# A change to a kernel

A Trainium2 kernel in Tile. Each change is traced through the code before it is run; then its result is given, and at the end why.

## The inputs

From the reference program:

~~~python
D_MODEL = 1024
BATCH = 1
SEQ = 128
DEPTH = 1
DEC_BATCH = 1
DEC_SEQ = 512
PAST_LEN = 128
F32 = jnp.float32
GRID_W = 64
DA_HEADS = 4
DA_HEAD_DIM = 64
DA_WIDTH = DA_HEADS * 2 * DA_HEAD_DIM
ROPE_PAIRS_PER_AXIS = DA_HEAD_DIM // 4
ROPE_BASE = 10000.0
Q_BLOCK = 128
RW_HEADS = 8
RW_HEAD_DIM = 64
RW_WIDTH = RW_HEADS * RW_HEAD_DIM
DECAY_LORA = 64
AAA_LORA = 64
GATE_LORA = 128
RW_COLS = 3 * RW_WIDTH + DECAY_LORA + AAA_LORA + GATE_LORA
RW_LNX_EPS = 64e-5
N_IN = 3 * DA_WIDTH + RW_COLS + 2 * D_MODEL
D_FF = 2816
CONV_W = 3
LN_EPS = 1e-5
ALPHA = (2.0 * DEPTH) ** 0.25
BETA = (8.0 * DEPTH) ** -0.25
kernel_name = 'hybrid_diffattn_birwkv7_prefix_dit_step'
_drawn_inputs = setup_inputs
def setup_inputs(seed: int = 0) -> dict:
    key = jax.random.key(seed)
    ks = iter(jax.random.split(key, 48))
    def nrm(shape, scale):
        return scale * jax.random.normal(next(ks), shape, F32)
    L = DEPTH
    D = D_MODEL
    return {
        'x_prompt': nrm((BATCH, SEQ, D), 1.0),
        'x_sample': nrm((DEC_BATCH, DEC_SEQ, D), 1.0),
        'cache_k': nrm((DEC_BATCH, L, PAST_LEN, DA_HEADS, 2, DA_HEAD_DIM), 1.0),
        'cache_v': nrm((DEC_BATCH, L, PAST_LEN, DA_HEADS, 2 * DA_HEAD_DIM), 1.0),
        'state_rwkv': nrm((DEC_BATCH, L, 2, RW_HEADS, RW_HEAD_DIM, RW_HEAD_DIM), 0.1),
        'c': nrm((DEC_BATCH, D), 1.0),
        'c_ctx': nrm((D,), 1.0),
        'w_ada': nrm((L, D, 6 * D), D ** -0.5),
        'b_ada': nrm((L, 6 * D), 0.02),
        'w_in': nrm((L, D, N_IN), D ** -0.5),
        'rw_mu': jax.random.uniform(next(ks), (L, 2, RW_COLS), F32, 0.0, 0.5),
        'rw_w0': nrm((L, 2, RW_WIDTH), 0.5),
        'rw_w_up': nrm((L, 2, DECAY_LORA, RW_WIDTH), 0.5 * DECAY_LORA ** -0.5),
        'rw_a0': nrm((L, 2, RW_WIDTH), 0.3),
        'rw_a_up': nrm((L, 2, AAA_LORA, RW_WIDTH), AAA_LORA ** -0.5),
        'rw_g_up': nrm((L, GATE_LORA, RW_WIDTH), GATE_LORA ** -0.5),
        'rw_k_k': 0.85 + nrm((L, RW_WIDTH), 0.05),
        'rw_k_a': 1.0 + nrm((L, RW_WIDTH), 0.05),
        'rw_r_k': nrm((L, RW_HEADS, RW_HEAD_DIM), 0.1),
        'rw_lnx_g': 1.0 + nrm((L, RW_WIDTH), 0.05),
        'rw_lnx_b': nrm((L, RW_WIDTH), 0.02),
        'da_lambda': nrm((L, 4, DA_HEAD_DIM), 0.1),
        'da_subln_g': 1.0 + nrm((L, 2 * DA_HEAD_DIM), 0.05),
        'w_o_attn': nrm((L, DA_WIDTH, D), DA_WIDTH ** -0.5),
        'w_o_rwkv': nrm((L, RW_WIDTH, D), RW_WIDTH ** -0.5),
        'w_out': nrm((L, D, D), BETA * D ** -0.5),
        'ln1_g': 1.0 + nrm((L, D), 0.05),
        'ln1_b': nrm((L, D), 0.02),
        'w_up': nrm((L, D, 2 * D_FF), D ** -0.5),
        'conv_w': nrm((L, CONV_W, D_FF), CONV_W ** -0.5),
        'conv_b': nrm((L, D_FF), 0.02),
        'w_down': nrm((L, D_FF, D), BETA * D_FF ** -0.5),
        'ln2_g': 1.0 + nrm((L, D), 0.05),
        'ln2_b': nrm((L, D), 0.02),
    }
def setup_inputs(seed=0):
    import zlib
    import numpy as np
    out = dict(_drawn_inputs(seed))
    spreads = {}
    factors = {'state_rwkv': 8.0,
     'rw_lnx_g': 8.0,
     'rw_lnx_b': 48.707,
     'da_lambda': 2.856,
     'da_subln_g': 8.0,
     'ln1_b': 2.996,
     'conv_b': 8.0,
     'ln2_b': 2.844}
    for name, (base, spread) in spreads.items():
        noise = np.random.default_rng([zlib.crc32(name.encode()), seed]).standard_normal(out[name].shape)
        drawn = base * np.exp(spread * noise) if base else spread * noise
        out[name] = __import__('jax').numpy.asarray(drawn.astype(out[name].dtype))
    for name, factor in factors.items():
        out[name] = (out[name] * factor).astype(out[name].dtype)
    return out
~~~

## The kernel

This version passes the check below. Parts that the changes do not touch are left out, as marked.

~~~python
import math
from contextlib import ExitStack
import numpy as np
import concourse.bass as bass
import concourse.tile as tile
from concourse import mybir
from concourse.masks import make_identity
from concourse._compat import with_exitstack
F32 = mybir.dt.float32
F32R = mybir.dt.float32r
AF = mybir.ActivationFunctionType
ALU = mybir.AluOpType
AX = mybir.AxisListType
PSUM = bass.MemoryType.PSUM
P = 128
TP, TS, T = 128, 512, 640
D = 1024
KB = D // P
DFF = 2816
NJ = DFF // P
ALPHA = 2.0 ** 0.25
LN_EPS = 1e-5
LNX_EPS = 64e-5
LAM_INIT = 0.8 - 0.6 * math.exp(-0.3 * 0)
HALF = T // 2
NCH = 10
CH = 64
FH = 1
QSB = 3
PINL = 0
LATE = (0, 0, 0, 0)
HJ, HR = 99, 6
TA = 0
FILLS = (1, 5, 0, 3, 5)
GROUPS = (5, 5, 5, 7)
XQ, XB, SB, GB = (), 2, 4, 7
ULO = ()
EX = (2, 5)
USM = (0, 1, 2, 3)
GLP = 0
FP = 0
UPB = 1
RXA = 1
TJS = 5
BD = ((1,1),(2,1),(3,1),(4,0),(4,1))
KV = ()
KS = ()
MQ = 0
PRE = 'gvggg'
RNB = ((0, 5),)
ADB = 8
AD = (0, 4, 8, 12, 16, 18, 18, 18, 18)
EVA = (1,2,3)
EVZ = (1, 3)
TP_ = (2,)
TPZ = (2,)
LOP = (0,3)
LOZ = (2,3)
EH = math.exp(-0.5)
@with_exitstack
def tile_layer(ctx, tc, x_prompt, x_sample, cache_k, cache_v, state_rwkv, c, c_ctx, w_ada, b_ada, w_in,
# ... lines 62 to 66 left out
    def chain(prev, bi):
        if prev is not None:
            tc.add_manual_dep(bi.ins, prev.ins.name,
                              mybir.DependencyInfo(mybir.DependencyClass.NoSync, mybir.DependencyReason.DATA),
                              reason="psum group order")
        return bi
    const = ctx.enter_context(tc.tile_pool(name="const", bufs=1))
    wpool = ctx.enter_context(tc.tile_pool(name="wpool", bufs=2))
    psD = ctx.enter_context(tc.tile_pool(name="psD", bufs=2, space=PSUM))
    ident = const.tile([P, P], F32, name="ident")
    make_identity(nc, ident)
    mhalf = const.tile([P, 1], F32, name="mhalf")
# ... lines 79 to 85 left out
    def flat(ap):
        while len(ap.shape) > 1:
            names = " ".join(f"d{i}" for i in range(len(ap.shape)))
            ap = ap.rearrange(f"{names} -> ({names})")
        return ap
    vT = const.tile([P, 288], F32, name="vT")
    def load_vecs(lst, base, pool, queue, **kw):
        tl = pool.tile([P, P], F32, name=f"vrow{base}", **kw)
        r = 0
        for name, ap, n in lst:
            queue.dma_start(out=tl[r:r + n, :], in_=flat(ap).rearrange("(a p) -> a p", p=P))
            vcol[name] = base + r
            r += n
        return tl, r, base
    def turn_vecs(tl, r, base, pool, **kw):
        ps = pool.tile([P, 512], F32, name="ps_v", **kw)
        nc.tensor.transpose(out=ps[:, 0:r], in_=tl[0:r, :], identity=ident[0:r, 0:r])
        nc.vector.tensor_copy(out=vT[:, base:base + r], in_=ps[:, 0:r])
    def vec(name, k=0, n=1):
        return vT[:, vcol[name] + k:vcol[name] + k + n]
    s32 = const.tile([P, KB, 32], F32, name="s32")
    sil = const.tile([P, 2 * KB], F32, name="sil")
    modT = const.tile([P, 48, 2], F32, name="modT")
    mod_dram = tc.dram_tile([2, 6 * D], F32, name="mod_dram")
    def ada_steps(c0, n, load, ps, small):
# ... lines 111 to 113 left out
        def step(kb):
            wa = load(w_ada[kb * P:(kb + 1) * P, c0:c0 + n])
            if bank[0] is None:
                bank[0] = psD.tile([P, 512], F32, name="ps_d")
            elif callable(bank[0]):
                bank[0] = bank[0]()
            ps = bank[0]
            for j in range(4):
                prev[0] = chain(prev[0], nc.tensor.matmul(ps[32 * j:32 * j + 32, 0:wd], s32[:, kb, :], wa[:, j * wd:(j + 1) * wd],
                                start=kb == 0, stop=kb == KB - 1))
        def finish():
            bias, adas, ps = small("ada_b"), small("adas"), bank[0]
            nc.gpsimd.memset(bias, 0.0)
            for v in range(2):
                nc.scalar.dma_start(out=bias[v::32, 0:wd], in_=b_ada[c0:c0 + n].rearrange("(j n) -> j n", n=wd))
            nc.vector.tensor_tensor(out=adas[:, 0:wd], in0=ps[:, 0:wd], in1=bias[:, 0:wd], op=ALU.add)
            for v in range(2):
                (nc.gpsimd if MQ == 1 and n == 512 else nc.sync if MQ == 2 and n == 512 else nc.scalar).dma_start(out=mod_dram[v, c0:c0 + n].rearrange("(j n) -> j n", n=wd), in_=adas[v::32, 0:wd])
            ps2 = psD.tile([P, 512], F32, name="ps_d")
            nj = wd // P
            for jj in range(nj):
                nc.tensor.transpose(out=ps2[:, jj * P:(jj + 1) * P], in_=adas[:, jj * P:(jj + 1) * P], identity=ident)
            nc.vector.tensor_copy(
                out=modT[:, c0 // P:(c0 + n) // P, :].rearrange("p (j jj) v -> p j jj v", j=4),
                in_=ps2[:, 0:wd].rearrange("p (jj j r) -> p j jj r", jj=nj, j=4)[:, :, :, 0:2])
        return [lambda kb=kb: step(kb) for kb in range(KB)] + [finish]
    def ada_pool(pool, n, bufs):
        def load(src):
            wa = pool.tile([P, n], F32, name="wa", tag="wa", bufs=bufs)
            nc.sync.dma_start(out=wa, in_=src)
            return wa
        return load, lambda nm: pool.tile([P, 512], F32, name=nm, tag=nm, bufs=1)
    def mod(vec_i, kb, v):
        return modT[:, vec_i * 8 + kb, v:v + 1]
    SLAB = 4
    pin = tc.keep_in_program_order
    def load_w(src, kb, ncol=P, lo_eng=None, pin=lambda i: i):
        slabs = []
        for s0 in range(0, kb, SLAB):
            n = min(SLAB, kb - s0)
            ws = wpool.tile([P, n, ncol], F32, name="ws", tag="ws", bufs=3)
            pin(nc.sync.dma_start(out=ws, in_=src[s0 * P:(s0 + n) * P, :].rearrange("(k p) n -> p k n", p=P)))
            wh = wpool.tile([P, n, ncol], F32R, name="wh", tag="wh", bufs=3)
            wl = wpool.tile([P, n, ncol], F32R, name="wl", tag="wl", bufs=3)
            nc.scalar.copy(out=wh, in_=ws)
            (lo_eng or nc.gpsimd).tensor_tensor(out=wl, in0=ws, in1=wh.bitcast(F32), op=ALU.subtract)
            slabs.append((s0, n, wh, wl))
        return slabs
    def dense(slabs, kb, xh, xl, evac, extra=0, new=None):
        pss = [None, None]
        for s0, n, wh, wl in slabs:
            for hf in range(2):
                sl = slice(hf * (HALF + extra), extra + (hf + 1) * HALF)
                if s0 == 0:
                    pss[hf] = new() if new else psD.tile([P, 512], F32, name="ps_d")
# ... lines 169 to 176 left out
    def split(hi, lo, src, lo_eng=None):
        nc.scalar.copy(out=hi, in_=src)
        (lo_eng or nc.vector).tensor_tensor(out=lo, in0=src, in1=hi.bitcast(F32), op=ALU.subtract)
# ... lines 180 to 182 left out
    dv = const.tile([P, 14 + 8 + 8 + 4 + 4 + 4 + 1], F32, name="dv")
# ... lines 184 to 189 left out
    hpool = h_ctx.enter_context(tc.tile_pool(name="hpool", bufs=1, side="right"))
    hh = hpool.tile([P, KB, 2 + T], F32R, name="hh")
    hl = hpool.tile([P, KB, 2 + T], F32R, name="hl")
    def project_in(w, evac, scale=1.0, new=None):
        def ev(hf, pd):
            if hf == 0:
                ev.bs = const.tile([P, 2], F32, name="bs", tag="bs", bufs=2)
                nc.vector.tensor_scalar(out=ev.bs, in0=pd[:, 0:2], scalar1=scale, scalar2=None, op0=ALU.mult)
                evac(slice(0, TP), pd[:, 2:2 + TP], ev.bs[:, 0:1])
                evac(slice(TP, HALF), pd[:, 2 + TP:2 + HALF], ev.bs[:, 1:2])
            else:
                evac(slice(HALF, T), pd, ev.bs[:, 1:2])
        dense(w, KB, hh, hl, ev, 2, new)
    W_RW = 1536
    psR = mixin.enter_context(tc.tile_pool(name="psR", bufs=1, space=PSUM))
    def bank(pool, tag, bufs=1):
        return pool.tile([P, 512], F32, name="ps_" + tag, tag=tag, bufs=bufs)
    cb = mixin.enter_context(tc.tile_pool(name="cb", bufs=1))
    mk = cb.tile([P, 2, P], F32, name="mk")
    nc.sync.dma_start(out=mk, in_=masks.rearrange("d p n -> p d n"))
    bl = cb.tile([P, 2, P], F32, name="bl")
    nc.sync.dma_start(out=bl, in_=blocks.rearrange("d p n -> p d n"))
    bones, cmat = bl[:, 0, :], bl[:, 1, :]
    scm = cb.tile([P, NCH, 65], mybir.dt.bfloat16, name="scm")
    nc.gpsimd.memset(scm, 1.0)
    nc.gpsimd.memset(scm[:, :, 0:1], 0.0)
    raw = [cb.tile([P, 644], F32, name=f"raw{i}") for i in range(2)]
    for rt in raw:
        nc.gpsimd.memset(rt, 0.0)
    lw, xw, xa = (cb.tile([P, T], F32R, name=n_) for n_ in ("lw", "xw", "xa"))
    sg = cb.tile([P, T], F32, name="sg")
    with tc.tile_pool(name="start", bufs=1) as sp, tc.tile_pool(name="psS", bufs=2, space=PSUM) as psS:
        xts = [sp.tile([P, 5, 256], F32, name=f"xt{q}") for q in range(4)]
        wst = [sp.tile([P, SLAB, P], F32, name=f"wst{q}") for q in range(4)]
        shb = sp.tile([P, 512], F32, name="shb")
        sh = sp.tile([P, KB, 32], F32, name="sh")
        shh, shl = (sp.tile([P, KB, 32], F32R, name=n_) for n_ in ("shh", "shl"))
        v0 = load_vecs(vecs0, 256, sp, nc.scalar)
        wfh, wfl = (sp.tile([P, KB, 4, P], F32R, name=n_) for n_ in ("wfh", "wfl"))
        wab = [sp.tile([P, KB, 256], F32, name=f"wa{q}") for q in range(6)]
        def load_first(b, blk):
            for s0 in (0, SLAB):
                ws = wst[2 * (b % 2) + s0 // SLAB]
                nc.sync.dma_start(out=ws, in_=w_in[s0 * P:(s0 + SLAB) * P, W_RW + blk * P:W_RW + (blk + 1) * P].rearrange("(k p) n -> p k n", p=P))
                split(wfh[:, s0:s0 + SLAB, b, :], wfl[:, s0:s0 + SLAB, b, :], ws, nc.gpsimd)
        def load_ada1(y, q):
            wa = wab[q] if y else wab[(q + 4) % 6]
            nc.sync.dma_start(out=wa, in_=w_ada[:, D * y + 256 * q:D * y + 256 * q + 256].rearrange("(k p) n -> p k n", p=P))
            return wa
        def ada1(ps, was, turned, dst, bias):
# ... lines 240 to 247 left out
            adas = sp.tile([P, n * P], F32, name="adas", tag=f"adas{n}", bufs=2 if n == 1 else 1)
# ... lines 249 to 256 left out
        def first_dense(b, pss, kbs):
            for hf in range(2):
                sl = slice(2 + hf * HALF, 2 + (hf + 1) * HALF)
                for kb in kbs:
                    for z, (w, x) in enumerate(((wfh, hh), (wfh, hl), (wfl, hh))):
                        nc.tensor.matmul(pss[hf][:, 0:HALF], w[:, kb, b, :], x[:, kb, sl], start=kb == 0 and z == 0, stop=kb == KB - 1 and z == 2)
# ... lines 263 to 272 left out
        pss = [[psD.tile([P, 512], F32, name="ps_d") for _ in range(2)], [bank(psR, "m", 2) for _ in range(2)]]
        for q in range(4):
# ... lines 275 to 278 left out
            ps = psS.tile([P, 512], F32, name="ps_ada", tag="ada")
# ... lines 280 to 299 left out
        ps, ps2 = (psS.tile([P, 512], F32, name="ps_ada", tag="ada") for _ in range(2))
# ... lines 301 to 305 left out
        ps = psS.tile([P, 512], F32, name="ps_ada", tag="ada")
# ... lines 307 to 312 left out
        ps = psS.tile([P, 512], F32, name="ps_ada", tag="ada")
        for b in range(4):
            nc.tensor.transpose(out=ps[:, b * 32:(b + 1) * 32], in_=shb[0:32, b * P:(b + 1) * P], identity=ident[0:32, 0:32])
        bias0 = cb.tile([P, 4, 2], F32, name="bias0")
# ... lines 317 to 330 left out
        firsts = [[psD.tile([P, 512], F32, name="ps_d") for _ in range(2)], [bank(psR, "m", 2) for _ in range(2)]]
# ... lines 332 to 334 left out
    def token_shift(blk, out, pool, first=None, new=None):
        rt = raw[nraw[0] % 2]
        nraw[0] += 1
        def evac(cols, pd, bias):
            o = 1 if cols.start == 0 else 3
            nc.scalar.activation(out=rt[:, o + cols.start:o + cols.stop], in_=pd, func=AF.Identity, bias=bias)
# ... lines 341 to 346 left out
        tmp = pool.tile([P, 650], F32, name="shtmp", tag="f", bufs=FB)[:, 0:642]
# ... lines 348 to 352 left out
    psX = mixin.enter_context(tc.tile_pool(name="psX", bufs=2, space=PSUM))
    nx = [0]
    def newx():
        nx[0] += 1
        return None if len(fills) <= sum(LATE) or nx[0] % 2 == 0 else lambda: psX.tile([P, 512], F32, name="ps_x", tag="x")
    rwctx = ExitStack()
    FB = 8
    rp = rwctx.enter_context(tc.tile_pool(name="rp", bufs=1, reuse_waits="tile"))
    def ft(name, w=T):
        return rp.tile([P, 650], F32, name=name, tag="f", bufs=FB)[:, 0:w]
# ... lines 363 to 373 left out
    R = [dict() for _ in range(4)]
    def rw_a(i):
        cs = slice(i * P, (i + 1) * P)
        upw = cb.tile([P, 2, P], F32, name="upw", tag="upw", bufs=1)
        nc.sync.dma_start(out=upw[0:64], in_=rw_w_up[:, :, cs].rearrange("d k n -> k d n"))
        nc.sync.dma_start(out=upw[64:128], in_=rw_a_up[:, :, cs].rearrange("d k n -> k d n"))
        ups_ = rp.tile([P, 2, 2, P], F32R, name="ups", tag="ups", bufs=UPB)
# ... lines 381 to 384 left out
        gup = cb.tile([P, P], F32, name="gup", tag="gup", bufs=2)
        nc.sync.dma_start(out=gup, in_=rw_g_up[:, cs])
        st_in = cb.tile([64, 2, 2, 64], F32, name="st_in", tag="st_in", bufs=2)
        for d in range(2):
            nc.sync.dma_start(out=st_in[:, d], in_=state_rwkv[d, 2 * i:2 * i + 2].rearrange("h v k -> v h k"))
        r, kr = (rp.tile([P, T], F32, name=n_, tag="rk", bufs=2) for n_ in ("r", "kr"))
        v = rp.tile([P, T], F32, name="v", tag="v", bufs=2)
# ... lines 392 to 395 left out
    def rsqrt_heads(x, op, floor):
        ps = bank(psR, "m", 2)
        for b in range(5):
            nc.tensor.matmul(ps[:, 2 * b:2 * b + 2], x[:, b * P:(b + 1) * P], bones[:, 0:P:64], start=True, stop=True)
        rn = rp.tile([P, 5, 2], F32, name="rn", tag="rn", bufs=2)
        nc.vector.tensor_scalar(out=rn, in0=ps[:, 0:10].rearrange("p (b e) -> p b e", e=2), scalar1=floor, scalar2=None, op0=op)
        for b0, b1 in RNB:
            nc.gpsimd.tensor_tensor(out=rn[:, b0:b1], in0=rn[:, b0:b1], in1=mhalf.unsqueeze(2).broadcast_to([P, b1 - b0, 2]), op=ALU.pow)
        return rn
    def spread(rn):
        rx = ft("rx").rearrange("p (b m) -> p b m", m=P)
        for b0, b1 in RNB:
            (nc.scalar.copy if RXA == 1 else nc.gpsimd.tensor_copy if RXA == 2 else nc.vector.tensor_copy)(
                out=rx[:, b0:b1].rearrange("p b (e m) -> p b e m", e=2), in_=rn[:, b0:b1].unsqueeze(3).broadcast_to([P, b1 - b0, 2, CH]))
        for hf in range(2):
            ps = bank(psR, "m", 2)
            for t0, n, b, o in ((0, 128, 0, 0), (128, 128, 1, 0), (256, 64, 2, 0), (0, 64, 2, 64), (64, 128, 3, 0), (192, 128, 4, 0))[3 * hf:3 * hf + 3]:
                nc.tensor.matmul(ps[:, t0:t0 + n], rx[:, b, :], ident[:, o:o + n], start=True, stop=True)
            yield ps
    PE_ = [nc.vector if ch == "v" else nc.gpsimd for ch in PRE]
    def rw_b(i):
# ... lines 417 to 423 left out
        AR = [rp.tile([P, NCH, 2, CH], F32, name=f"AR{d}", tag=f"ar{d}", bufs=2) for d in range(2)]
        BK = [rp.tile([P, NCH, 2, CH], F32, name=f"BK{d}", tag="bk", bufs=2) for d in range(2)]
        gs = rp.tile([P, 2, 12], F32, name="gs", tag="gs", bufs=2)
# ... lines 427 to 429 left out
        for d in range(2):
            ld = rp.tile([P, NCH, 65], F32, name="ld", tag="f", bufs=FB)
# ... lines 432 to 445 left out
            E = ld
# ... lines 447 to 449 left out
            tm = rp.tile([P, NCH], F32, name="tm", tag="tm", bufs=2)
# ... lines 451 to 459 left out
            md = rp.tile([P, NCH], F32, name="md", tag="md", bufs=2)
# ... lines 461 to 463 left out
            big = rp.tile([P, NCH, 65], F32, name="big", tag="f", bufs=FB)
# ... lines 465 to 488 left out
    def rw_c(i):
        AR, BK, v, vrev = (R[i][k] for k in ("AR", "BK", "v", "vrev"))
        MS = rp.tile([P, 4 * NCH, P], F32, name="MS", tag="ms")
# ... lines 492 to 510 left out
    def rw_d(i):
        BK, v, vrev = (R[i][k] for k in ("BK", "v", "vrev"))
        UV = rp.tile([P, 2, 2, NCH, CH], F32, name="UV", tag="uv")
# ... lines 514 to 522 left out
        BT = rp.tile([P, 2 * NCH, P], F32, name="BT", tag="bt")
# ... lines 524 to 530 left out
    def rw_i(i):
        MS = R[i]["MS"]
        X = rp.tile([104, 32, 32], F32, name="X", tag="st")
        tmp = rp.tile([104, 256], F32, name="tmpx", tag="tmpx")
# ... lines 535 to 563 left out
    def rw_m(i):
        AR, BT, UV, gs, st_in, MS = (R[i][k] for k in ("AR", "BT", "UV", "gs", "st_in", "MS"))
        Y11 = rp.tile([32, 40, 32], F32, name="Y11", tag="bk", bufs=2)
        nc.vector.transpose(out=Y11, in_=MS[0:32, :, 0:32])
        Vt = rp.tile([64, 40, 32], F32, name="Vt", tag="bk", bufs=2)
# ... lines 569 to 582 left out
        ST = rp.tile([P, 2, NCH, CH], F32, name="ST", tag="st")
# ... lines 584 to 588 left out
        FS = rp.tile([P, 2, CH], F32, name="FS", tag="fs")
# ... lines 590 to 600 left out
        def step(ins, rs, state, last):
            ps = bank(psR, "ch", 2)
            r1, pu, pst = (ps[:, 128 * q:128 * q + 128] for q in range(3))
            if state:
# ... lines 605 to 608 left out
                R1 = rp.tile([64, 2, 2, CH], F32, name="R1", tag="r1", bufs=2)
# ... lines 610 to 626 left out
            for k, (d, cc) in enumerate(ins):
# ... lines 628 to 632 left out
                else:
                    S0g = rp.tile([P, CH], F32, name="S0g", tag="s0g", bufs=3)
# ... lines 635 to 641 left out
        fo = rp.tile([64, 2, P], F32, name="fo", tag="tmpx")
# ... lines 643 to 648 left out
    def rw_e(i):
        AR, MS, UV, ST = (R[i][k] for k in ("AR", "MS", "UV", "ST"))
# ... lines 651 to 691 left out
    OB = 4
    AQ = nc.scalar
    PQ = nc.sync
    fl = fctx.enter_context(tc.tile_pool(name="fill", bufs=1, side="right", reuse_waits="tile"))
    rope = fl.tile([P, 2, 72], F32, name="rope")
    nc.sync.dma_start(out=rope, in_=rope_t.rearrange("a p n -> p a n"))
    def turn(eng, x, a):
        x3 = x.rearrange("p (y x) -> p y x", x=64)
        eng.tensor_tensor(out=x3, in0=x3, in1=rope[:, a, 0:8].unsqueeze(2).broadcast_to([P, 8, 64]), op=ALU.mult)
        eng.tensor_tensor(out=x3, in0=x3, in1=rope[:, a, 8:72].unsqueeze(1).broadcast_to([P, 8, 64]), op=ALU.mult)
    def values(n4):
        vt = fl.tile([P, T], F32, name="vt", tag="o", bufs=OB)
        def evac(cols, pd, bias):
            nc.scalar.activation(out=vt[:, cols], in_=pd, func=AF.Identity, bias=bias)
        project_in(load_w(w_in[:, 1024 + n4 * P:1024 + (n4 + 1) * P], KB), evac, new=newx())
        vs = fl.tile([P, 5, P], F32, name="vs", tag="o", bufs=OB)
        for z0, nz in ((0, 4), (4, 1)):
            ps = psD.tile([P, 512], F32, name="ps_d")
# ... lines 710 to 714 left out
    def qk(h, col, out, scale, keyoff):
        w = load_w(w_in[:, col:col + P], KB)
        def evac(cols, pd, bias):
            nc.scalar.activation(out=out[:, cols], in_=pd, func=AF.Identity, scale=scale, bias=bias)
        project_in(w, evac, scale, newx())
        sw = fl.tile([P, TS], F32, name="sw", tag="o", bufs=OB)
        for b in range(4):
            AQ.dma_start(out=sw[32 * b:32 * b + 32, :], in_=out[32 * (b ^ 1):32 * (b ^ 1) + 32, TP:T])
        turn(nc.gpsimd, sw, 1)
        turn(nc.vector, out[:, TP:T], 0)
        nc.vector.tensor_tensor(out=out[:, TP:T], in0=out[:, TP:T], in1=sw, op=ALU.add)
    def qk_head(h):
        def ot(name, dt=F32):
            return fl.tile([P, T], dt, name=name, tag="o", bufs=OB)
        for z, (col, scale) in enumerate(((h * P, 0.125), (512 + h * P, 1.0))):
# ... lines 730 to 732 left out
            if z == 1:
                ck = ot("ck")
                nc.sync.dma_start(out=ck[:, 0:P], in_=cache_k[:, h * P:(h + 1) * P])
                ps = psD.tile([P, 512], F32, name="ps_d")
# ... lines 737 to 750 left out
    def gate(br, n):
        tg = fl.tile([P, T], F32, name="tg", tag="o", bufs=OB)
        col = 3328 + br * D + n * P
        def ev_g(cols, pd, bias):
            nc.scalar.activation(out=tg[:, cols], in_=pd, func=AF.Tanh, scale=0.5, bias=bias)
        late = PINL and len(fills) <= sum(LATE)
        project_in(load_w(w_in[:, col:col + P], KB, **({"pin": pin} if late else {})), ev_g, 0.5, newx())
        AQ.dma_start(out=g_dram[br, n], in_=tg)
    HP = 4000
    def hp(*fs):
        with tc.high_priority(offset=HP):
            for f in fs:
                f()
# ... lines 764 to 767 left out
    def fill(n):
        for f in fills[:n]:
            f()
            done = nf - len(fills)
            del fills[0]
    def pair(i):
        hp(lambda: rw_b(i), lambda: rw_e(i - 1), lambda: rw_c(i), lambda: rw_i(i), lambda: rw_d(i), lambda: rw_m(i), lambda: rw_f(i - 1))
# ... lines 775 to 780 left out
    F = FILLS
# ... lines 782 to 798 left out
    mosp = wctx.enter_context(tc.tile_pool(name="mosp", bufs=1, reuse_waits="tile"))
    actx = ExitStack()
    ap_ = actx.enter_context(tc.tile_pool(name="att", bufs=1, reuse_waits="tile"))
    psA = actx.enter_context(tc.tile_pool(name="psA", bufs=1, space=PSUM, reuse_waits="tile"))
    def abank(tag):
        return psA.tile([P, 512], F32, name=tag, tag=tag)
    lq = ap_.tile([1, 4, 64], F32, name="lq")
    nc.scalar.dma_start(out=lq, in_=da_lambda.rearrange("(o a) k -> o a k", o=1))
    lp = ap_.tile([1, 2, 64], F32, name="lp")
    nc.vector.tensor_tensor(out=lp, in0=lq[:, 0::2, :], in1=lq[:, 1::2, :], op=ALU.mult)
    ls = ap_.tile([1, 2], F32, name="ls")
    nc.vector.tensor_reduce(out=ls, in_=lp, axis=AX.X, op=ALU.add)
    nc.scalar.activation(out=ls, in_=ls, func=AF.Exp)
    l1 = ap_.tile([1, 1], F32, name="l1")
    nc.vector.tensor_tensor(out=l1, in0=ls[:, 1:2], in1=ls[:, 0:1], op=ALU.subtract)
    nc.vector.tensor_scalar(out=l1, in0=l1, scalar1=-LAM_INIT, scalar2=None, op0=ALU.add)
    ones1 = ap_.tile([1, P], F32, name="ones1")
# ... lines 816 to 818 left out
    nlam = ap_.tile([P, 1], F32, name="nlam")
    nc.vector.tensor_copy(out=nlam, in_=ps[:, 0:1])
    def load_head(h):
        qs, kh, kl = [], [], []
        for m in range(2):
            rows = slice(64 * m, 64 * m + 64)
            for lst, nm, w, z, ys, nb in ((qs, "qs", T, 0, (0, 1), QSB), (kh, "ks", T + P, 1, (0, 0), 2 * QSB), (kl, "ks", T + P, 1, (1, 1), 2 * QSB)):
                t_ = ap_.tile([P, w], F32R, name=nm, tag=nm, bufs=nb)
# ... lines 827 to 829 left out
        V = ap_.tile([P, 6, P], F32, name="V", tag="V", bufs=2)
        nc.sync.dma_start(out=V[:, 0:5, :], in_=v_dram[h].rearrange("b p n -> p b n"))
        nc.sync.dma_start(out=V[:, 5, :], in_=cache_v[:, h * P:(h + 1) * P])
        oh = ap_.tile([P, 5, P], F32, name="oh", tag="oh", bufs=2)
        ss = ap_.tile([P, 5], F32, name="ss", tag="ss", bufs=2)
        return V, qs, kh, kl, oh, ss
    def attend(head, t5):
# ... lines 837 to 840 left out
        zz = ap_.tile([P, 2], F32, name="zz", tag="zz", bufs=2)
        for m in range(2):
            S = psA.tile([P, 2, 512], F32, name="S", tag="S", bufs=2)
# ... lines 844 to 847 left out
            mx = ap_.tile([P, 1], F32, name="mx", tag="mx", bufs=2)
            nc.vector.tensor_reduce(out=mx, in_=S[:, :, 0:nh], axis=AX.XY, op=ALU.max, negate=True)
            pt = ap_.tile([P, 2 * nh], F32, name="pt", tag="pt", bufs=4).rearrange("p (z n) -> p z n", z=2)
            nc.scalar.activation(out=pt[:, :, 0:nh], in_=S[:, :, 0:nh], func=AF.Exp, bias=mx, accum_out=zz[:, m:m + 1])
            pz.append(pt)
        rz = ap_.tile([P, 2], F32, name="rz", tag="rz", bufs=2)
# ... lines 854 to 857 left out
        aT = ap_.tile([P, 5 * P], F32, name="aT", tag="aT", bufs=2)
# ... lines 859 to 870 left out
        junk = ap_.tile([P, P], F32, name="junk", tag="junk", bufs=1)
        nc.scalar.activation(out=junk, in_=oh[:, t5, :], func=AF.Square, accum_out=ss[:, t5:t5 + 1])
    def finish_head(h, head):
        oh, ss = head[4:6]
        nc.vector.tensor_scalar(out=ss, in0=ss, scalar1=1.0 / P, scalar2=LN_EPS, op0=ALU.mult, op1=ALU.add)
        nc.gpsimd.tensor_tensor(out=ss, in0=ss, in1=mhalf.broadcast_to([P, 5]), op=ALU.pow)
        nc.vector.tensor_tensor(out=oh, in0=oh, in1=ss.unsqueeze(2).broadcast_to([P, 5, P]), op=ALU.mult)
        Tp = psA.tile([P, 2, 512], F32, name="S", tag="S", bufs=2)
        Tf = Tp.rearrange("p z n -> p (z n)")
        for t5 in range(5):
            nc.tensor.transpose(out=Tf[:, t5 * P:(t5 + 1) * P], in_=oh[:, t5, :], identity=ident)
        nc.scalar.activation(out=mos[0][:, h, :], in_=Tf[:, 0:T], func=AF.Copy, scale=sub8)
        nc.vector.scalar_tensor_tensor(out=mos[1][:, h, :], in0=Tf[:, 0:T], scalar=sub8, in1=mos[0][:, h, :].bitcast(F32),
                                       op0=ALU.mult, op1=ALU.subtract)
    wap = actx.enter_context(tc.tile_pool(name="wap", bufs=1, reuse_waits="tile"))
    mos = [mosp.tile([P, 4, T], F32R, name=f"mo{x}") for x in "hl"]
# ... lines 887 to 890 left out
        for t5 in range(5):
# ... lines 892 to 899 left out
    def load_split(pool, nm, src):
        th, tl = (pool.tile([P, 4, T], F32R, name=nm + x, bufs=1) for x in "hl")
        for q in range(4):
            tf = pool.tile([P, T], F32, name="tf", tag="tf", bufs=2)
            nc.sync.dma_start(out=tf, in_=src[q])
            split(th[:, q, :], tl[:, q, :], tf, nc.gpsimd)
        return th, tl
    def project(pool, br, xs, wo, n):
        tg = pool.tile([P, T], F32, name="tg", tag="tg", bufs=3)
        nc.sync.dma_start(out=tg, in_=g_dram[br, n])
        def ev_o(hf, pd):
            sl = slice(hf * HALF, (hf + 1) * HALF)
            nc.vector.scalar_tensor_tensor(out=tg[:, sl], in0=tg[:, sl], scalar=1.0, in1=pd, op0=ALU.add, op1=ALU.mult)
        dense(load_w(wo[:, n * P:(n + 1) * P], 4), 4, xs[0], xs[1], ev_o)
        return tg
# ... lines 915 to 924 left out
    opool = op_ctx.enter_context(tc.tile_pool(name="opool", bufs=1, side="right", reuse_waits="tile"))
    oph, opl = (opool.tile([P, 7, 4, HALF], F32R, name=f"op{x}") for x in "hl")
    mpool_ctx = ExitStack()
    mpool = mpool_ctx.enter_context(tc.tile_pool(name="mpool", bufs=1, side="right", reuse_waits="tile"))
    mh = mpool.tile([P, KB, T], F32R, name="mh")
    ml = mpool.tile([P, KB, T], F32R, name="ml")
    with tc.tile_pool(name="yp", bufs=2, reuse_waits="tile") as yp:
        for n in range(KB):
            ma = yp.tile([P, T], F32, name="ma", tag="ma", bufs=3)
# ... lines 934 to 939 left out
    tail = ctx.enter_context(tc.tile_pool(name="tail", bufs=1, reuse_waits="tile"))
    zacc = tail.tile([P, 5, D], F32, name="zacc")
    sc2 = tail.tile([P, 2, KB, 2], F32, name="sc2")
# ... lines 943 to 946 left out
    def norm_stats(z, pool):
        st = pool.tile([P, 2, 6], F32, name="bst", tag="bst", bufs=2)
        for b in range(2):
            nc.vector.bn_stats(out=st[:, b, :], in_=z[:, b * 512:(b + 1) * 512])
        return norm_rest(st, pool)
    def norm_rest(st, pool):
        mv = pool.tile([P, 2], F32, name="bmv", tag="bmv", bufs=2)
        nc.vector.bn_aggr(out=mv, in_=st)
        nc.vector.tensor_scalar(out=mv[:, 1:2], in0=mv[:, 1:2], scalar1=LN_EPS, scalar2=None, op0=ALU.add)
        nc.gpsimd.tensor_tensor(out=mv[:, 1:2], in0=mv[:, 1:2], in1=mhalf, op=ALU.pow)
        return mv
    psF = ctx.enter_context(tc.tile_pool(name="psF", bufs=1, space=PSUM, reuse_waits="tile"))
    def five_banks():
        return [psF.tile([P, 512], F32, name=f"acc{t}", tag=f"acc{t}") for t in range(5)]
    def mix_products(ps, t5, wo, k):
        a_h, a_l = mh[:, k, t5 * P:(t5 + 1) * P], ml[:, k, t5 * P:(t5 + 1) * P]
        for q, (lhs, w) in enumerate(((a_h, wo[0]), (a_h, wo[1]), (a_l, wo[0]))):
            nc.tensor.matmul(ps, lhs, w, start=k == 0 and q == 0, stop=k == KB - 1 and q == 2)
    wup = ctx.enter_context(tc.tile_pool(name="wup", bufs=1, reuse_waits="tile"))
    ups = []
    def load_up(j, pool):
        if j:
            for c0 in (j * P, DFF + j * P):
                ws = pool.tile([P, KB, P], F32, name="wu", tag="wu", bufs=4)
                nc.sync.dma_start(out=ws, in_=w_up[:, c0:c0 + P].rearrange("(k p) n -> p k n", p=P))
                ups.extend((ws[:, 0:4, :], ws[:, 4:8, :]))
            return
        for q in range(4):
            k0, c0 = 4 * (q % 2), DFF * (q // 2)
            ws = wpool.tile([P, 4, P], F32, name="ws", tag="ws", bufs=3) if q < 3 else wup.tile([P, 4, P], F32, name="w0")
            pin(nc.sync.dma_start(out=ws, in_=w_up[k0 * P:(k0 + 4) * P, c0:c0 + P].rearrange("(k p) n -> p k n", p=P)))
            ups.append(ws)
    with tc.tile_pool(name="p_out", bufs=1, reuse_waits="tile") as po:
        def gate_half(pool, y):
            gb1 = pool.tile([P, 2, 512], F32, name=f"gb1{y}")
            pin(nc.sync.dma_start(out=gb1, in_=mod_dram[:, 2 * D + 512 * y:2 * D + 512 * y + 512].partition_broadcast(P)))
            return gb1
        def residual(ps, t5, zs, gb1):
            tmp = po.tile([P, 512], F32, name="gm", tag="gm", bufs=2)
            zt = zacc[:, t5, zs]
            nc.vector.scalar_tensor_tensor(out=tmp, in0=ps, scalar=0.5, in1=gb1[:, 0 if t5 == 0 else 1, :], op0=ALU.mult, op1=ALU.mult)
            nc.vector.scalar_tensor_tensor(out=zt, in0=zt, scalar=ALPHA, in1=tmp, op0=ALU.mult, op1=ALU.add)
        zs = slice(0, 512)
        ada_ctx = ExitStack()
        pa = ada_ctx.enter_context(tc.tile_pool(name="p_ada", bufs=1, reuse_waits="tile"))
        def load_ada(src):
            wa = pa.tile([P, 512], F32, name="wa", tag="wa", bufs=ADB)
            pin(nc.sync.dma_start(out=wa, in_=src))
            return wa
        adas = []
        for y in range(2):
            adas += ada_steps(5 * D + 512 * y, 512, load_ada, psF.tile([P, 512], F32, name="ps_ada", tag="extra"),
                              lambda nm: pa.tile([P, P], F32, name=nm, tag=nm, bufs=1))
        accs = five_banks()
# ... lines 1001 to 1011 left out
        for t5 in range(5):
            residual(accs[t5], t5, zs, gb_a)
        ada_ctx.close()
        po2 = ada_ctx.enter_context(tc.tile_pool(name="p_out2", bufs=1, reuse_waits="tile"))
        zs = slice(512, 1024)
        wo = []
        for k in range(KB):
            ws = wpool.tile([P, 512], F32, name="ws", tag="ws", bufs=3)
            pin(nc.sync.dma_start(out=ws, in_=w_out[k * P:(k + 1) * P, zs]))
            hi, lo = ((po if k < 4 else po2).tile([P, 512], F32R, name=f"{n_}{k}") for n_ in ("woh", "wol"))
            split(hi, lo, ws, nc.vector if k in KS else nc.gpsimd)
            wo.append((hi, lo))
        accs = five_banks()
        for t5 in range(5):
# ... lines 1026 to 1032 left out
            hf = po2.tile([P, KB, P], F32, name="hf2", tag="hf2", bufs=2)
            tt = po2.tile([P, 3, 4, 64], F32, name="tt", tag="tt", bufs=2)
            for k0 in (0, 4):
                pt = psD.tile([P, 512], F32, name="ps_d")
                for k in range(4):
                    nc.tensor.transpose(out=pt[:, k * P:(k + 1) * P], in_=z1[:, (k0 + k) * P:(k0 + k + 1) * P], identity=ident)
                for k in range(4):
                    if k in (EVA if t5 < 4 else EVZ):
                        nc.scalar.activation(out=hf[:, k0 + k, :], in_=pt[:, k * P:(k + 1) * P], func=AF.Identity,
                                             scale=sc2[:, 0, k0 + k, v:v + 1], bias=sc2[:, 1, k0 + k, v:v + 1])
                    else:
                        nc.vector.tensor_scalar(out=hf[:, k0 + k, :], in0=pt[:, k * P:(k + 1) * P], scalar1=sc2[:, 0, k0 + k, v:v + 1],
# ... lines 1045 to 1047 left out
            for q, (o, x0, x1) in enumerate(((t1, b12, hf[:, 0:4, 0:64]), (t2, b22, t1), (b12, b22, b12), (t4, t2, b21))):
                (nc.gpsimd if q in (TP_ if t5 < 4 else TPZ) else nc.vector).tensor_tensor(out=o, in0=x0, in1=x1, op=ALU.subtract)
            cols = slice(64 * t5, 64 * t5 + 64)
            for i, (q, n, src) in enumerate(((0, 2, hf.rearrange("p (y k) n -> p y k n", y=2)[:, :, :, 0:64]), (2, 1, b22.unsqueeze(1)),
# ... lines 1052 to 1056 left out
    with tc.tile_pool(name="mlp", bufs=2, reuse_waits="tile") as mp:
        gb2 = mp.tile([P, 2, D], F32, name="gb2", bufs=1)
        nc.scalar.dma_start(out=gb2, in_=mod_dram[:, 5 * D:6 * D].partition_broadcast(P))
        ln_ctx = ExitStack()
        lnp = ln_ctx.enter_context(tc.tile_pool(name="lnp", bufs=1, reuse_waits="tile"))
        more, lnb = [], [None]
        def carry(i):
            if i % 5 == 0:
                lnb[0] = lnp.tile([P, D], F32, name="lnb", tag="lnb")
                nc.scalar.dma_start(out=lnb[0], in_=(ln1_b if i else ln1_g).partition_broadcast(P))
                nc.scalar.activation(out=lnb[0], in_=lnb[0], func=AF.Copy, scale=ALPHA)
            z1 = zacc[:, i % 5, :]
            tc.keep_in_program_order(nc.vector.tensor_tensor(out=z1, in0=z1, in1=lnb[0], op=ALU.add if i > 4 else ALU.mult))
        def row(name):
            return mp.tile([P, 644], F32, name=name, tag="row", bufs=4)
        ur = [mp.tile([P, 644], F32, name=f"ur{i}", bufs=1) for i in range(2)]
        for t_ in ur:
            nc.gpsimd.memset(t_, 0.0)
        def up_weights(j):
            if j:
                load_up(j, mp)
            a11, a12, a21, a22 = ups[4 * j:4 * j + 4]
            s1, s2, s3, s4 = (mp.tile([P, 4, P], F32, name="sums", tag="sums", bufs=SB) for _ in range(4))
            for q, (o, x0, x1, op) in enumerate(((s1, a21, a22, ALU.add), (s2, s1, a11, ALU.subtract),
                                                 (s4, a12, s2, ALU.subtract), (s3, a11, a21, ALU.subtract))):
                (nc.vector if q in USM else nc.gpsimd).tensor_tensor(out=o, in0=x0, in1=x1, op=op)
            ops = []
            for q, a in enumerate((a11, s2, a12, s1, s4, s3, a22)):
                wh, wl = ((more[0] if more and q in XQ else wpool).tile([P, 4, P], F32R, name=n_, tag=n_, bufs=XB if more and q in XQ else 3) for n_ in ("wh", "wl"))
                split(wh, wl, a, nc.vector if q in ULO else nc.gpsimd)
                ops.append((wh, wl))
            return ops
        def ffn_block(j):
# ... lines 1090 to 1092 left out
            s1, u2, u3, s5 = (mp.tile([P, HALF], F32, name=n_, tag="s", bufs=4) for n_ in ("s1", "u2", "u3", "s5"))
            def five(x):
                return x.rearrange("p (b n) -> p b n", n=64)
            def halves(h):
                return ((rt[:, 1 + 64 * h:65 + 64 * h], slice(0, 64)),
                        (rt[:, 131:643].rearrange("p (b n) -> p b n", n=P)[:, :, 64 * h:64 * h + 64], slice(64, HALF)))
            def product(q, b):
                wh, wl = ops[q]
                ps = (psF.tile([P, 512], F32, name="ps_e", tag="extra") if q in EX else psD.tile([P, 512], F32, name="ps_d"))[:, 0:HALF]
                for k in range(4):
                    for z, (w, x) in enumerate(((wh, oph), (wh, opl), (wl, oph))):
                        nc.tensor.matmul(ps, w[:, k, :], x[:, b, k, :], start=k == 0 and z == 0, stop=k == 3 and z == 2)
                return ps
            def gate_out(h, ps, other, op):
                nc.vector.tensor_tensor(out=vt[:, 0:T].rearrange("p (b h n) -> p b h n", h=2, n=64)[:, :, h, :], in0=other, in1=ps, op=op)
            def put(h, other, ps):
                for dst, sl in halves(h):
                    x0, x1 = (other[:, sl], ps[:, sl]) if sl.start == 0 else (five(other[:, sl]), five(ps[:, sl]))
                    nc.vector.tensor_tensor(out=dst, in0=x0, in1=x1, op=ALU.add)
# ... lines 1112 to 1118 left out
            gate_out(1, five(pq), five(s5), ALU.add)
            gate_out(0, five(product(6, 6)), five(u3), ALU.subtract)
            tmp = row("ctmp")[:, 0:642]
            nc.scalar.activation(out=tmp, in_=rt[:, 1:643], func=AF.Identity, scale=vec("cw", NJ + j), bias=vec("cb", j))
            nc.vector.scalar_tensor_tensor(out=tmp, in0=rt[:, 0:642], scalar=vec("cw", j), in1=tmp, op0=ALU.mult, op1=ALU.add)
            nc.vector.scalar_tensor_tensor(out=tmp, in0=rt[:, 2:644], scalar=vec("cw", 2 * NJ + j), in1=tmp, op0=ALU.mult, op1=ALU.add)
            nc.scalar.activation(out=ge[:, 0:TP], in_=tmp[:, 0:128], func=AF.Gelu_apprx_tanh)
            nc.scalar.activation(out=ge[:, TP:T], in_=tmp[:, 130:642], func=AF.Gelu_apprx_tanh)
            nc.vector.tensor_tensor(out=ge, in0=vt[:, 0:T], in1=ge, op=ALU.mult)
            gh = mp.tile([P, T], F32R, name="gh", tag="gh", bufs=GB)
            gl = mp.tile([P, T], F32R, name="gl", tag="gl", bufs=GB)
            split(gh, gl, ge, nc.gpsimd if GLP else None)
            return gh, gl
        def down_one(acc, t5, g, wh, wl, first, last):
            a_h, a_l = g[0][:, t5 * P:(t5 + 1) * P], g[1][:, t5 * P:(t5 + 1) * P]
            nc.tensor.matmul(acc, a_h, wh, start=first, stop=False)
            nc.tensor.matmul(acc, a_h, wl, start=False, stop=False)
            nc.tensor.matmul(acc, a_l, wh, start=False, stop=last)
        def down(j, first, last, g, col, accs):
            ws = wpool.tile([P, 512], F32, name="ws", tag="ws", bufs=3)
            nc.sync.dma_start(out=ws, in_=w_down[j * P:(j + 1) * P, col:col + 512])
            wh, wl = (wpool.tile([P, 512], F32R, name=n_, tag=n_, bufs=3) for n_ in ("wh", "wl"))
            split(wh, wl, ws)
            for t5 in range(5):
                down_one(accs[t5], t5, g, wh, wl, first, last)
        def flush(acc, t5, col, eng):
            f = row("fz")[:, 0:512]
            nc.vector.tensor_tensor(out=f, in0=acc, in1=gb2[:, 0 if t5 == 0 else 1, col:col + 512], op=ALU.mult)
            eng.tensor_tensor(out=zacc[:, t5, col:col + 512], in0=zacc[:, t5, col:col + 512], in1=f, op=ALU.add)
        def finish(t5, acc, st):
            z = zacc[:, t5, :]
            flush(acc, t5, 512, nc.vector)
            nc.vector.bn_stats(out=st[:, 1, :], in_=z[:, 512:1024])
            mv = norm_rest(st, mp)
            nm = mp.tile([P, 1], F32, name="nm", tag="nm", bufs=2)
            nc.vector.scalar_tensor_tensor(out=nm, in0=mv[:, 0:1], scalar=-1.0, in1=mv[:, 1:2], op0=ALU.mult, op1=ALU.mult)
            for y in range(2):
                zs = slice(512 * y, 512 * y + 512)
                if y and t5 == 4:
                    nc.vector.tensor_scalar(out=z[:, zs], in0=z[:, zs], scalar1=mv[:, 0:1], scalar2=mv[:, 1:2], op0=ALU.subtract, op1=ALU.mult)
                else:
                    nc.scalar.activation(out=z[:, zs], in_=z[:, zs], func=AF.Identity, scale=mv[:, 1:2], bias=nm)
                nc.vector.tensor_tensor(out=z[:, zs], in0=z[:, zs], in1=lnb2[:, 0, zs], op=ALU.mult)
                (nc.vector if (t5, y) in BD else nc.gpsimd).tensor_tensor(out=z[:, zs], in0=z[:, zs], in1=lnb2[:, 1, zs], op=ALU.add)
                nc.sync.dma_start(out=y_prompt[:, zs] if t5 == 0 else y_sample[(t5 - 1) * P:t5 * P, zs], in_=z[:, zs])
        groups = GROUPS
        TJ = TJS
        starts = [sum(groups[:i]) for i in range(len(groups))]
        gs = {}
        def block(j):
            gs[j] = ffn_block(j)
            if j < 10:
                carry(j)
            if j == 9:
                ln_ctx.close()
                more.append(ln_ctx.enter_context(tc.tile_pool(name="xp", bufs=1, reuse_waits="tile")))
        block(0)
        for j0, n in zip(starts, groups):
            js = list(range(j0, j0 + n))
            accs = five_banks()
            pending = [j0]
            for j in js[1:]:
                block(j)
                pending.append(j)
                if j != js[-1]:
                    j_ = pending.pop(0)
                    down(j_, j_ == js[0], False, gs[j_], 0, accs)
            for j_ in pending:
                down(j_, j_ == js[0], j_ == js[-1], gs[j_], 0, accs)
            for t5 in range(5):
                flush(accs[t5], t5, 0, nc.gpsimd if FP else nc.vector)
            gs_ = [gs[j] for j in js]
            if js[-1] + 1 < NJ:
                block(js[-1] + 1)
                accs = five_banks()
                for j, g in zip(js, gs_):
                    down(j, j == js[0], j == js[-1], g, 512, accs)
                for t5 in range(5):
                    flush(accs[t5], t5, 512, nc.gpsimd if FP else nc.vector)
                continue
            accs = five_banks()
            op_ctx.close()
            ep = op_ctx.enter_context(tc.tile_pool(name="ep", bufs=1, side="right", reuse_waits="tile"))
            lnb2 = ep.tile([P, 2, D], F32, name="lnb2", bufs=1)
            nc.scalar.dma_start(out=lnb2[:, 0, :], in_=ln2_g.partition_broadcast(P))
            nc.scalar.dma_start(out=lnb2[:, 1, :], in_=ln2_b.partition_broadcast(P))
            sts = []
            for t5 in range(5):
                st = ep.tile([P, 2, 6], F32, name=f"st{t5}", bufs=1)
                nc.vector.bn_stats(out=st[:, 0, :], in_=zacc[:, t5, 0:512])
                sts.append(st)
            for j, g in list(zip(js, gs_))[:n - TJ]:
                down(j, j == js[0], False, g, 512, accs)
            ends = []
            for j, g in list(zip(js, gs_))[n - TJ:]:
                ws = wpool.tile([P, 512], F32, name="ws", tag="ws", bufs=3)
                nc.sync.dma_start(out=ws, in_=w_down[j * P:(j + 1) * P, 512:1024])
                wh, wl = (ep.tile([P, 512], F32R, name=f"{n_}{j}", bufs=1) for n_ in ("wdh", "wdl"))
                split(wh, wl, ws)
                ends.append((g, wh, wl))
            for t5 in range(5):
                for e, (g, wh, wl) in enumerate(ends):
                    down_one(accs[t5], t5, g, wh, wl, False, e == TJ - 1)
                finish(t5, accs[t5], sts[t5])
        ln_ctx.close()
def _constants():
    n = TS
    row = np.repeat(np.arange(n // 64, dtype=np.float32), 64)
    col = np.tile(np.arange(64, dtype=np.float32), n // 64)
    inv = np.float32(10000.0) ** (-np.arange(16, dtype=np.float32) / np.float32(16))
    ang = np.concatenate([row[:, None] * inv, col[:, None] * inv], -1).astype(np.float32)
    cos, sin = np.cos(ang).T, np.sin(ang).T
    cos, sin = np.tile(cos, (4, 1)), np.concatenate([-sin, sin, -sin, sin], 0)
    by_row = (np.arange(P) % 32 < 16)[:, None]
    rope = np.stack([np.concatenate([np.where(by_row, t[:, ::64], 1), np.where(by_row, 1, t[:, :64])], 1) for t in (cos, sin)]).astype(np.float32)
    s = np.arange(64)
    strict = (s[:, None] < s[None, :]).astype(np.float32)
    incl = (s[:, None] <= s[None, :]).astype(np.float32)
    incl_r = ((63 - s)[:, None] >= s[None, :]).astype(np.float32)
    masks = np.stack([np.tile(np.concatenate([strict, incl], 1), (2, 1)), np.tile(np.concatenate([strict, incl_r], 1), (2, 1))])
    bones = np.kron(np.eye(2), np.ones((64, 64))).astype(np.float32)
    blocks = np.stack([bones, np.eye(P, dtype=np.float32) - bones / np.float32(64)]).astype(np.float32)
    return {"rope_t": rope, "masks": masks, "blocks": blocks}
_SHAPES = {
# ... lines 1243 to 1249 left out
_OUTS = [((TP, D), (1, TP, D)), ((TS, D), (1, TS, D)), ((TP, 512), (1, 1, TP, 4, 2, 64)), ((TP, 512), (1, 1, TP, 4, 128)),
         ((2, 8, 64, 64), (1, 1, 2, 8, 64, 64))]
def kernel(**inputs):
    import concourse.bacc as _bacc
    from concourse.bass_utils import run_bass_kernel_spmd as _run
    nc = _bacc.Bacc("TRN2", target_bir_lowering=False, num_devices=1)
    arrays, args = {}, []
    given = {n: np.ascontiguousarray(inputs[n]).reshape(s) for n, s in _SHAPES.items()}
    given.update(_constants())
    for name, a in given.items():
        arrays[f"in_{name}_dram"] = a
        args.append(nc.dram_tensor(f"in_{name}_dram", a.shape, mybir.dt.from_np(a.dtype), kind="ExternalInput").ap())
    for i, (shape, _) in enumerate(_OUTS):
        args.append(nc.dram_tensor(f"out_{i}_dram", shape, F32, kind="ExternalOutput").ap())
# ... lines 1264 to 1268 left out
~~~

## The check

Each version is built for the chip and then run in the instruction-level simulator with its race detector on. The run must end, and the outputs must be finite and agree with the reference within bounds. A version can fail by a data race, a semaphore race, a deadlock, NaN or inf, wrong values, a read of memory that it has not written, or a refusal by the build. The simulator fills memory that was never written with NaN and refuses most reads of bytes that still belong to an earlier tile. Tile gives a tile its slot at its first write; tiles of one tag take their slots in the order in which the code first writes them, while other ready work may be reordered; a deadlock over slots is found when the kernel is built.

## Change 1, to the kernel above

~~~diff
--- before.py
+++ after.py
@@ -41,7 +41,7 @@
 FP = 0
 UPB = 1
 RXA = 1
-TJS = 5
+TJS = 7
 BD = ((1,1),(2,1),(3,1),(4,0),(4,1))
 KV = ()
 KS = ()
@@ -1150,16 +1150,10 @@
             flush(acc, t5, 512, nc.vector)
             nc.vector.bn_stats(out=st[:, 1, :], in_=z[:, 512:1024])
             mv = norm_rest(st, mp)
-            nm = mp.tile([P, 1], F32, name="nm", tag="nm", bufs=2)
-            nc.vector.scalar_tensor_tensor(out=nm, in0=mv[:, 0:1], scalar=-1.0, in1=mv[:, 1:2], op0=ALU.mult, op1=ALU.mult)
             for y in range(2):
                 zs = slice(512 * y, 512 * y + 512)
-                if y and t5 == 4:
-                    nc.vector.tensor_scalar(out=z[:, zs], in0=z[:, zs], scalar1=mv[:, 0:1], scalar2=mv[:, 1:2], op0=ALU.subtract, op1=ALU.mult)
-                else:
-                    nc.scalar.activation(out=z[:, zs], in_=z[:, zs], func=AF.Identity, scale=mv[:, 1:2], bias=nm)
-                nc.vector.tensor_tensor(out=z[:, zs], in0=z[:, zs], in1=lnb2[:, 0, zs], op=ALU.mult)
-                (nc.vector if (t5, y) in BD else nc.gpsimd).tensor_tensor(out=z[:, zs], in0=z[:, zs], in1=lnb2[:, 1, zs], op=ALU.add)
+                nc.vector.scalar_tensor_tensor(out=z[:, zs], in0=z[:, zs], scalar=mv[:, 0:1], in1=lnb2[:, 0, zs], op0=ALU.subtract, op1=ALU.mult)
+                nc.vector.scalar_tensor_tensor(out=z[:, zs], in0=z[:, zs], scalar=mv[:, 1:2], in1=lnb2[:, 1, zs], op0=ALU.mult, op1=ALU.add)
                 nc.sync.dma_start(out=y_prompt[:, zs] if t5 == 0 else y_sample[(t5 - 1) * P:t5 * P, zs], in_=z[:, zs])
         groups = GROUPS
         TJ = TJS
~~~

### Trace

1. The diff, hunk by hunk.
 - `TJS = 5` becomes `TJS = 7`. Read through `TJ = TJS`, it sets two slices, `[:n - TJ]` and `[n - TJ:]`, and the `e == TJ - 1` stop flag. It touches the `ep` tiles `wdh{j}`/`wdl{j}`, the `wpool` tags `ws`, `wh` and `wl`, and the PSUM tags `acc0`..`acc4`.
 - In `finish`, the tile `nm` (tag `nm`, pool `mp`) goes, with its VectorE instruction.
 - In `finish`, the activation or `tensor_scalar` pair, the multiply by `lnb2[:, 0]` and the add of `lnb2[:, 1]` become two `nc.vector.scalar_tensor_tensor` calls. `BD` is no longer used there.

2. Loop counts of the first hunk. `GROUPS = (5, 5, 5, 7)`, so `starts = [0, 5, 10, 15]`. The first three groups reach `continue`, since `js[-1] + 1` is 5, 10, 15, all below `NJ = 22`. Only the last group, js 15..21 with n = 7, reaches the code that uses `TJ`. Before, `[:2]` gave j = 15, 16 to `down`, and `[2:]` gave 17..21 to `ends`. After, `[:0]` is empty and `[0:]` gives all seven to `ends`.

3. Space for the longer `ends`. `ep` holds `lnb2` at 2 x 1024 x 4 = 8192 bytes, 14 weight tiles at 2048 = 28672 bytes (20480 before), and five small `st` tiles at 48 bytes before padding. It opens after `op_ctx.close()`, which frees `oph` and `opl`: 2 x 7 x 4 x 320 x 4 = 71680 bytes on the same side. About 37 KB goes into 70 KiB, so space is sufficient.

4. Slots for `ws`: seven trips through `bufs=3`. Trip 0 (j = 15) is written by the sync DMA and read by `split`. Trip 3 takes a slot once the first `split` has read its tile. `split` writes `ep` tiles with a name each and `bufs=1`, so it waits on no matmul of this column-512 group there. No cycle arises. `gh`/`gl` have `GB = 7`, and the seven of the last group are live together in both versions.

5. The accumulation flags on `accs`. Does any matmul of this group still open it? `down` passes `j == js[0]` as `first`, and `down_one` uses it in `start=first`. With the first loop empty, `down` is never called on these five banks. The remaining call is `down_one(accs[t5], t5, g, wh, wl, False, e == TJ - 1)`. For t5 = 0, e = 0 the three matmuls have `start=False`, `start=False`, `start=False`. The same holds for e = 3 and for e = 6, where only `stop` becomes true. So none of the 21 matmuls per bank carries the start flag. In the version before, j = 15 carried it.

6. What the banks hold then. `psF` has `bufs=1`, so each `acc{t}` tag has one slot. Its last user is the column-0 group of js 15..21: 21 matmuls into all 512 columns and 128 partitions, the first with `start=True`, then read by `flush(accs[t5], t5, 0, ...)`. The Trainium skill's PSUM page states that a matmul without `first_mm` adds where `has_written` is set, and that VectorE accesses do not change the bits. Nothing printed between that `flush` and the new group clears those banks: `block` is not called again, and `product` writes `ps_e` or `ps_d`, which are other tiles. The bits are set, so each output becomes the column-0 sum of js 15..21 plus the column-512 sum. Both are finite.

7. Where this goes. `finish` runs `flush(acc, t5, 512, nc.vector)`, which multiplies by `gb2` and adds into `zacc[:, t5, 512:1024]`. The error has the size of a whole partial FFN sum over 7 of 22 blocks, and `bn_stats` then takes it into the mean and variance for both halves. `y_prompt` and `y_sample` are wrong in every row. Could the accumulation count as a read of another tile's bytes? No printed line settles it. The simulator follows the written-bits, which gives a plain addition.

8. The new `finish` arithmetic. The first instruction gives (z - mean) * g, the second times rstd plus b. This equals ((z - mean) * rstd) * g + b, so the algebra holds. Operands: `z` and `lnb2` are both SBUF fp32 tiles starting at partition 0, with [P, 1] scalars from `mv`, legal for VectorE. Output over `in0` has the same address pattern. The removed `nm` has no other reader in the printed lines. `mv[:, 1:2]` comes from the GpSimd pow, and Tile tracks that dependency, as it tracks the scalar-queue loads of `lnb2` and the store's read of `z`. This hunk is sound.

9. Weighing. The missing start flag is certain on every schedule, raises nothing while running, and leaves finite data. The forecast is wrong values in the y outputs; a refusal over the earlier tile's data in those banks is the lesser possibility.

Verdict before the run: it gives wrong values (chance of passing: 3 in 100).

### Result

The version read memory that it had not written, or went out of bounds.

~~~text
RuntimeError: Attempt to read data for psum tensor acc0_14408 (id: 704) accessed memory that's potentially conflicting with
  - acc0_13293 (line 960, id: 657)
~~~

## Trying a fix

Step 5 found it: no matmul of the last column-512 group starts the accumulation. `acc0_14408` (id 704) is that group's bank. It adds onto bytes of an earlier `acc0` tile, `acc0_13293` (id 657), allocated by `five_banks` at line 960, so the read is refused.

~~~diff
--- before.py
+++ after.py
@@ -1213,5 +1213,5 @@
             for t5 in range(5):
                 for e, (g, wh, wl) in enumerate(ends):
-                    down_one(accs[t5], t5, g, wh, wl, False, e == TJ - 1)
+                    down_one(accs[t5], t5, g, wh, wl, TJ == n and e == 0, e == TJ - 1)
                 finish(t5, accs[t5], sts[t5])
         ln_ctx.close()
~~~

With `TJ` and `n` both 7, the first of the 21 matmuls into each bank now starts the group and overwrites all 512 columns, so no earlier bytes are read. A smaller `TJ` still leaves the start to `down`. The 14 weight tiles take 28672 bytes of the space freed by `op_ctx.close()`. The rewritten normalisation is algebraically the same. The remaining risk is a fault in the longer `ends` list that the refusal hid, which looks small. Chance of passing: 93 in 100.

The patched version passed the check.

The run confirms that the start flag was the whole failure: the version with `TJS = 7` and the new `finish` passes, though it was not run on a chip. The patch cures the fault. It adds no wait and gives up no part of the change. The two hunks were only run together, so neither is proven alone. The only other printed caller of `down_one` is `down`. Its callers give it a `first` of `j == js[0]`, `j_ == js[0]` or, for the pending blocks, the same test, and need no mending as long as their loop reaches `js[0]`.

## Why change 1 failed

The deciding rule comes from the stated check: the simulator refuses most reads of bytes that still belong to an earlier tile. A matmul without the start flag adds to its destination where `has_written` is set, so there it counts as such a read, while one with the flag overwrites. Before the change, `down` for j = 15 carried the flag and protected these banks.

A chip would be harmed: by the Trainium skill's PSUM page, bits set by the column-0 matmuls stay set, so the column-0 sum would be added into columns 512..1023 (not run).

The trace in hindsight. Steps 5 and 6 reached the cause: no start flag and one slot per bank. The fault lies in step 7: "No printed line settles it. The simulator follows the written-bits, which gives a plain addition." The simulator does follow the written-bits, but it also refuses most reads of bytes that still belong to an earlier tile, and the printed check says so. An accumulating matmul reads its destination, and `five_banks()` makes new tiles on each call, which with `bufs=1` take the bytes of the earlier ones. The stated check therefore called for a refusal before any wrong value could reach `zacc`. Step 9 ranked that refusal below wrong values; the order should have been reversed, and its "raises nothing while running" is false in this check.

Step 8 agrees with the run: the patched version keeps the new `finish` arithmetic and passes. No second fault showed.

To carry over. When a change to a split point can empty the loop that opens a PSUM accumulation, check which remaining matmul carries `start`. If none does and the tile reuses a slot, expect the simulator to refuse the accumulate as a read of the earlier tile, ahead of wrong values.
